# A change to a kernel

A Trainium2 kernel in Tile. Each change is traced through the code before it is run; then its result is given, and at the end why.

## The inputs

From the reference program:

~~~python
D_MODEL = 2048
BATCH = 1
SEQ = 128
DEPTH = 1
DEC_BATCH = 1
DEC_SEQ = 256
PAST_LEN = 128
GRID_W = 64
GLA_HEADS = 4
GLA_DK = 128
GLA_DV = 256
GLA_KEY_WIDTH = GLA_HEADS * GLA_DK
GLA_VAL_WIDTH = GLA_HEADS * GLA_DV
GLA_RANK = 16
GLA_TAU = 16.0
FOURIER_GROUPS = 4
FOURIER_GROUP_DIM = 256
FOURIER_WIDTH = FOURIER_GROUPS * FOURIER_GROUP_DIM
IN_COLS = 2 * GLA_KEY_WIDTH + 2 * GLA_VAL_WIDTH + 2 * GLA_RANK + FOURIER_WIDTH
FFN_HIDDEN = ((8 * D_MODEL + 3 * 256 - 1) // (3 * 256)) * 256
N_MOD = 6
EPS = 1e-6
kernel_name = "hybrid_gla_fnet_diffusion_step"
_drawn_inputs = setup_inputs
def setup_inputs(seed: int = 0) -> dict:
    key = jax.random.key(seed)
    ks = jax.random.split(key, 32)
    f32 = jnp.float32
    nrm = lambda i, shape, s: (jax.random.normal(ks[i], shape, f32) * s)
    gain = lambda i, shape: 1.0 + 0.05 * jax.random.normal(ks[i], shape, f32)
    st_shape = (DEC_BATCH, DEPTH, GLA_HEADS, GLA_DK, GLA_DV)
    return {
        'x_prompt': nrm(0, (BATCH, SEQ, D_MODEL), 1.0),
        'x_sample': nrm(1, (DEC_BATCH, DEC_SEQ, D_MODEL), 1.0),
        'state_gla_fwd': nrm(2, st_shape, 1.0),
        'state_gla_bwd': nrm(3, st_shape, 1.0),
        'c': nrm(4, (DEC_BATCH, D_MODEL), 1.0),
        'c_ctx': nrm(5, (D_MODEL,), 1.0),
        'w_ada': nrm(6, (DEPTH, D_MODEL, N_MOD * D_MODEL), D_MODEL ** -0.5),
        'b_ada': nrm(7, (DEPTH, N_MOD * D_MODEL), 0.02),
        'norm_pre_mix': gain(8, (DEPTH, D_MODEL)),
        'norm_post_mix': gain(9, (DEPTH, D_MODEL)),
        'norm_pre_ffn': gain(10, (DEPTH, D_MODEL)),
        'norm_post_ffn': gain(11, (DEPTH, D_MODEL)),
        'w_in': nrm(12, (DEPTH, D_MODEL, IN_COLS), D_MODEL ** -0.5),
        'w_a2_fwd': nrm(13, (DEPTH, GLA_RANK, GLA_KEY_WIDTH), GLA_RANK ** -0.5),
        'b_a_fwd': nrm(14, (DEPTH, GLA_KEY_WIDTH), 0.1),
        'w_a2_bwd': nrm(15, (DEPTH, GLA_RANK, GLA_KEY_WIDTH), GLA_RANK ** -0.5),
        'b_a_bwd': nrm(16, (DEPTH, GLA_KEY_WIDTH), 0.1),
        'gla_out_norm': gain(17, (DEPTH, GLA_HEADS, GLA_DV)),
        'w_br_gla': nrm(18, (DEPTH, GLA_VAL_WIDTH, D_MODEL), GLA_VAL_WIDTH ** -0.5),
        'w_br_four': nrm(19, (DEPTH, FOURIER_WIDTH, D_MODEL), FOURIER_WIDTH ** -0.5),
        'w_gate': nrm(20, (DEPTH, D_MODEL, 2 * D_MODEL), D_MODEL ** -0.5),
        'b_gate': nrm(21, (DEPTH, 2 * D_MODEL), 0.02),
        'w_out': nrm(22, (DEPTH, D_MODEL, D_MODEL), D_MODEL ** -0.5),
        'w_ffn_gate': nrm(23, (DEPTH, D_MODEL, FFN_HIDDEN), D_MODEL ** -0.5),
        'w_ffn_up': nrm(24, (DEPTH, D_MODEL, FFN_HIDDEN), D_MODEL ** -0.5),
        'w_ffn_down': nrm(25, (DEPTH, FFN_HIDDEN, D_MODEL), FFN_HIDDEN ** -0.5),
    }
def setup_inputs(seed=0):
    import zlib
    import numpy as np
    out = dict(_drawn_inputs(seed))
    spreads = {}
    factors = {'state_gla_fwd': 6.813, 'state_gla_bwd': 6.951, 'gla_out_norm': 3.031, 'b_gate': 8.0}
    for name, (base, spread) in spreads.items():
        noise = np.random.default_rng([zlib.crc32(name.encode()), seed]).standard_normal(out[name].shape)
        drawn = base * np.exp(spread * noise) if base else spread * noise
        out[name] = __import__('jax').numpy.asarray(drawn.astype(out[name].dtype))
    for name, factor in factors.items():
        out[name] = (out[name] * factor).astype(out[name].dtype)
    return out
~~~

## The kernel

This version passes the check below. Parts that the changes do not touch are left out, as marked.

~~~python
import math
from contextlib import ExitStack
import numpy as np
import concourse.bass as bass
import concourse.tile as tile
from concourse import mybir
from concourse._compat import with_exitstack
from concourse.masks import make_identity
F32 = mybir.dt.float32
F32R = mybir.dt.float32r
U32 = mybir.dt.uint32
U16 = mybir.dt.uint16
AF = mybir.ActivationFunctionType
ALU = mybir.AluOpType
PSUM = bass.MemoryType.PSUM
DRAM = bass.MemoryType.DRAM
ENG = mybir.EngineType
P = 128
D = 2048
KT = D // P
TC = 128
TL = 256
T = TC + TL
CH = 64
# ... lines 25 to 31 left out
FC = 4
NFC = FT // FC
G = 1024
# ... lines 35 to 54 left out
def _constants():
# ... lines 56 to 58 left out
    same = (j // CH) == (i // CH)
# ... lines 60 to 84 left out
    pt = {}
# ... lines 86 to 88 left out
        pt[n] = np.cos(ang) * sc, np.sin(ang) * sc
# ... lines 90 to 96 left out
def tile_step(ctx: ExitStack, tc: tile.TileContext, a, o):
    nc = tc.nc
    PE, ACT, DVE, POOL, SP = nc.tensor, nc.scalar, nc.vector, nc.gpsimd, nc.sync
    ctx.enter_context(nc.allow_non_contiguous_dma(reason="small column loads"))
    const = ctx.enter_context(tc.tile_pool(name="const", bufs=1))
    actp = ctx.enter_context(tc.tile_pool(name="actp", bufs=1))
    wp = ctx.enter_context(tc.tile_pool(name="wp", bufs=4))
# ... lines 104 to 110 left out
    ident = const.tile([P, P], F32, name="ident")
    make_identity(nc, ident)
    cols = const.tile([P, 6, KT], F32, name="cols_b")
    norms = const.tile([P, 4, KT], F32, name="norms")
    bgate = const.tile([P, 32], F32, name="bgate")
    gnorm = const.tile([P, 8], F32, name="gnorm")
    mods = const.tile([P, 6, KT, 2], F32, name="mods")
    bsc1 = const.tile([P, 2, KT], F32, name="bsc1")
    msx = const.tile([P, 3], F32, name="msx")
    coef = const.tile([P, 32], F32, name="coef")
    selr = const.tile([P, 64], F32, name="selr")
# ... lines 122 to 125 left out
        return tuple(actp.tile([P, KT, T], F32R, tag=f"A_{n}", name=f"A_{n}") for n in ("hi", "lo"))
    def alloc_r(t, name):
        return tuple(actp.tile([P, 8, T], F32R, tag=f"{t}_{n}", name=f"{name}_{n}") for n in ("hi", "lo"))
# ... lines 129 to 167 left out
    HEAD = 3
# ... lines 169 to 171 left out
    first = [two(a["w_" + kind], j) for kind, _, j in ffn_order[:HEAD]]
    srcs += [f[g] for g in range(2) for f in first]
    for kind, _, j in ffn_order[HEAD:]:
# ... lines 175 to 177 left out
    def load(raw=None):
        n, src = next(srcs, (0, None))
# ... lines 180 to 184 left out
                raw = wp.tile([P, G], F32, tag="raw", name="raw", bufs=2)
# ... lines 186 to 188 left out
    def fold(raw):
        ws = fold_in[0].tile([P, 2, 4, P], F32, tag="ws", name="ws", bufs=2)
# ... lines 191 to 195 left out
    def split(at=None, eng=DVE, hold=False, defer=None):
        if raws:
# ... lines 198 to 201 left out
            if kind == "p1":
                r0 = first_of.pop()
                ws = fold_in[0].tile([P, G], F32, tag="ws", name="ws")
# ... lines 205 to 230 left out
    def push(at=None, eng=DVE, hold=False):
# ... lines 232 to 243 left out
    def gemm(dst, w, x, kts, n=P, n0=0, k0=0, first=True, last=True):
# ... lines 245 to 250 left out
    def proj(pool, x, dst, side=None):
        p = pool.tile([P, T], F32, tag="mm", name="pmm")
# ... lines 253 to 289 left out
        for _ in range(n):
            PE.matmul(dst, ones, spad.rearrange("p a b -> p (a b)")[:, 0:T], start=True, stop=True)
    def rsqrt(dst, src, scale):
        ACT.activation(dst, src, AF.Sqrt, bias=eps_t[:, 0:1], scale=scale)
        DVE.reciprocal(dst, dst)
    def rows(pool, dst, r, bufs=2):
# ... lines 296 to 298 left out
        PE.matmul(dst, ones, dg, start=True, stop=True)
    hf_d = dram.tile([P, KT, T], F32, name="hf_d")
    hT = alloc_A()
    psm = ctx.enter_context(tc.tile_pool(name="psm", bufs=3, space=PSUM))
    pss = ctx.enter_context(tc.tile_pool(name="pss", bufs=5, space=PSUM))
    with ExitStack() as s:
        pa = s.enter_context(tc.tile_pool(name="pa", bufs=1))
        spad = pa.tile([P, KT, 32], F32, name="spad")
        POOL.memset(spad, 0.0)
        pb = s.enter_context(tc.tile_pool(name="pb", bufs=2))
# ... lines 309 to 362 left out
        pv = [psm.tile([P, 512], F32, tag="mm", name="pv") for _ in range(3)]
        pv += [pss.tile([P, 512], F32, tag="side", name="pv") for _ in range(3)]
        pgm = pss.tile([P, 512], F32, tag="side", name="pgm")
        pgv, pmod = pgm[:, 0:256], pgm[:, 256:264]
        px = pss.tile([P, T], F32, tag="side", name="px")
# ... lines 368 to 392 left out
        def flush(acc, first, dst=None):
            if first:
                DVE.tensor_copy(acc, px)
            else:
                DVE.tensor_add(dst if dst is not None else acc, acc, px)
        def xprod(u, kb, w):
            def mm():
                for j, (x_, w_) in enumerate(passes(w)):
                    PE.matmul(px, w_[:, u * P : (u + 1) * P], hT[x_][:, kb, :], start=j == 0, stop=j == 2)
            return mm, lambda dst=None: flush(xacc[u], kb == 0, dst)
        def lrprod(kb):
            def mm():
# ... lines 405 to 408 left out
            return mm, lambda dst=None: flush(lracc, kb == 0, dst)
# ... lines 410 to 412 left out
        qs = [pa.tile([P, T], F32, name=f"qsA{n}") for n in range(2)]
        for k in range(KT):
            sq = qs[k] if k < 2 else scr[:, 4 + k % 4, :]
            ACT.activation(sq, xn(k), AF.Square)
            if k >= 2:
                DVE.tensor_add(qs[k % 2], qs[k % 2], sq)
        warm(px, spad, 11)
        for t in range(3):
            for n, q in enumerate(qs):
# ... lines 422 to 428 left out
        DVE.tensor_scalar_add(bsc1[:, 0, :], cols[:, 1, :], 1.0)
        DVE.tensor_scalar_add(bsc1[:, 1, :], cols[:, 4, :], 1.0)
        gemv(0, range(KT // 2, KT))
        ev = pb.tile([P, 256], F32, tag="ev", name="ev")
        ACT.copy(ev, pgv)
        for t in range(3):
            PE.matmul(px[:, t * P : (t + 1) * P], r0[:, t : t + 1].to_broadcast([P, P]), ident, start=True, stop=True)
        rstd = pa.tile([P, T], F32, name="rstdA")
        prev = None
        for kb in range(KT):
# ... lines 439 to 443 left out
            if kb == KT - 1:
                load()
                pre = pb.tile([P, KT // 2, 256], F32, tag="slab", name="pre", bufs=5).rearrange("p a b -> p (a b)")
                for n in range(2):
                    load(pre[:, G * n : G * n + G])
# ... lines 449 to 465 left out
            xr = hf if kb else qs[0]
# ... lines 467 to 470 left out
            if kb:
                ev = pb.tile([P, 256], F32, tag="ev", name="ev")
                ACT.copy(ev, pgv)
# ... lines 474 to 478 left out
            for m in range(2):
                PE.matmul(
                    pm[:, 2 * m : 2 * m + 2], ev[:, m * P : (m + 1) * P], cst[:, 0:2], start=True, stop=True,
                )
            if kb == 0:
                for _ in range(6):
                    PE.matmul(pv[5][:, 0:P], ones, ones, start=True, stop=True)
            pe_x(1)
            DVE.tensor_scalar(
                mods[:, 1, kb, :], pm[:, 2:4], bsc1[:, 0, kb : kb + 1], norms[:, 0, kb : kb + 1],
                op0=ALU.add, op1=ALU.mult,
            )
            DVE.tensor_scalar_add(mods[:, 0, kb, :], pm[:, 0:2], cols[:, 0, kb : kb + 1])
            for lo, hi, c in segs:
                DVE.tensor_scalar(
                    hf[:, lo:hi], xr[:, lo:hi], mods[:, 1, kb, c : c + 1], mods[:, 0, kb, c : c + 1],
                    op0=ALU.mult, op1=ALU.add,
                )
                if kb == 0:
                    ACT.activation(
                        hT[0][:, kb, lo:hi], xr[:, lo:hi], AF.Identity,
                        bias=mods[:, 0, kb, c : c + 1], scale=mods[:, 1, kb, c : c + 1],
# ... lines 501 to 504 left out
            else:
                ACT.copy(rstd, px)
# ... lines 507 to 522 left out
        qk = actp.tile([P, 8, T], F32, tag="C_hi", name="qk")
# ... lines 524 to 530 left out
        for t in range(3):
            vprod(KT - 1, prev[0], range(3), (t,))
            if t < XU:
                mm, fl = xprod(t, KT - 1, prev[1])
                mm()
# ... lines 536 to 543 left out
    adap = ctx.enter_context(tc.tile_pool(name="adap", bufs=1))
    def ada_finish(m, half, pr, ev):
        ACT.copy(ev, pr)
        yield True
        pt = pss.tile([P, 2, P], F32, tag="side", name="ptm")
        for b in range(2):
            PE.transpose(pt[:, b, :], ev[:, b * P : (b + 1) * P], ident)
        src = pt.rearrange("p b (j r) -> p j b r", r=32)
        mh = mods[:, m, 8 * half : 8 * half + 8, :]
        for c in range(2):
            DVE.tensor_copy(mh[:, :, c].rearrange("p (j b) -> p j b", b=2), src[:, :, :, c])
        bc = lambda v: v[:, 8 * half : 8 * half + 8].unsqueeze(2).to_broadcast([P, 8, 2])
        DVE.tensor_add(mh, mh, bc(bsc1[:, 1, :] if m == 4 else cols[:, m, :]))
# ... lines 557 to 566 stand in the diff
                    if k == 0:
                        DVE.tensor_scalar_mul(acc[:, c, :], w, cond[:, k, c : c + 1])
                    else:
                        DVE.scalar_tensor_tensor(
# ... lines 571 to 614 stand in the diff
    wnr = pk.tile([P, 8, KT], F32, name="wnr")
    def gate_unit(i, side):
        def dst(p):
            g = pk.tile([P, T], F32, tag="gz", name="gz", bufs=2)
            ACT.activation(g, p, AF.Identity, bias=bgate[:, i : i + 1])
            SP.dma_start(gates_d[i], g)
        proj(psm, hT, dst, side)
    with ExitStack() as s:
        pg = s.enter_context(tc.tile_pool(name="pg", bufs=1))
        cg = actp.tile([P, 8 * T], F32R, tag="C_lo", name="cg")
        tri, a2, lr = cg[:, 0:512], cg[0:98, 768:1792], cg[0:98, 7 * T : 8 * T]
        part = pg.tile([P, 512], F32R, name="a2part")
        raw3 = [pg.tile([P, 768], F32, tag=t, name="raw3") for t in ("la", "lah", "lal")]
        SP.dma_start(raw3[0][:, 0:640], a["consts"][:, 0:640])
        SP.dma_start(raw3[0][:, 640:736], a["consts"][:, C_SEL3 : C_SEL3 + 96])
        for c in range(2):
            src = a["a2"][:, 512 * c : 512 * c + 512]
            for n in range(3):
                SP.dma_start(raw3[1 + c][32 * n : 32 * n + 32, 0:512], src[0:32])
            SP.dma_start(raw3[1 + c][96:98, 0:512], src[32:33].to_broadcast([2, 512]))
# ... lines 635 to 643 left out
        def gla():
            def split2(tags, src):
                out = [pg.tile([P, src.shape[1], src.shape[2]], F32R, tag=t, name="part") for t in tags]
                split_act(*out, src)
                return out
            def mm3(dst, w, x, first, last):
                for j, (wi, xi) in enumerate(((0, 0), (0, 1), (1, 0))):
                    PE.matmul(dst, w[wi], x[xi], start=first and j == 0, stop=last and j == 2)
            for h in range(NH):
                vh = [[v[:, t, h * DV : (h + 1) * DV] for v in vr] for t in range(3)]
                kr = pss.tile([P, 3, P], F32, tag="side", name="kr")
                for t in range(3):
                    PE.transpose(kr[:, t, :], kT[:, h, t * P : (t + 1) * P], ident)
                krs = pg.tile([P, 3, P], F32, tag="krs", name="krs")
                ACT.copy(krs, kr)
# ... lines 659 to 664 left out
                for d in range(2):
                    s0.append(pg.tile([P, 1, DV], F32, tag=f"s0{d}", name="s0"))
                    SP.dma_start(s0[d], a["s0"][d, h])
                if h == 0:
                    yield 2
                qin, kin, kcr, kout, dec = [], [], [], [], []
                z = [pss.tile([P, n, 2, P], F32, tag="side", name="z") for n in (2, 1)]
# ... lines 672 to 675 left out
                    )
                la = pg.tile([P, 3, 2, P], F32, tag="la", name="la")
                lap = [la[:, 0:2], la[:, 2:3]]
                for n in range(2):
                    ACT.activation(lap[n], z[n], AF.Abs)
                ACT.activation(la, la, AF.Exp, scale=-1.0)
                ACT.activation(la, la, AF.Ln, bias=1.0)
                for n in range(2):
                    DVE.scalar_tensor_tensor(lap[n], z[n], 0.0, lap[n], op0=ALU.min, op1=ALU.subtract)
# ... lines 685 to 691 stand in the diff
                    bT = pss.tile([P, T], F32, tag="side", name="bT")
                    for t in range(3):
                        for j, l in enumerate((lah, lal)):
                            PE.matmul(
                                bT[:, t * P : (t + 1) * P], l[:, t, d], tri[:, d * P : (d + 1) * P],
                                start=j == 0, stop=j == 1,
                            )
                    sx = pss.tile([P, 2, P], F32, tag="side", name="sx")
                    for j, l in enumerate((lah, lal)):
# ... lines 701 to 713 left out
                    last = 0 if d else CH - 1
                    tot = chunks(eb)[:, :, d, last : last + 1]
                    kc = pg.tile([P, 3, CH], F32, tag=f"kc{d}", name="kc")
                    DVE.tensor_mul(kc, chunks(ki)[:, :, d, :], tot.to_broadcast([P, 3, CH]))
                    dc = pg.tile([P, 1], F32, tag=f"dc{d}", name="dc")
                    c = 5 if d else 2
                    e0, e1 = c * CH + last, (c + 1 - 2 * d) * CH + last
# ... lines 721 to 726 left out
                    yield 1
                kp = [split2((f"koh{d}", f"kol{d}"), kout[d]) for d in range(2)]
                yield 2
                ats = []
                for d in range(2):
                    ats.append(pss.tile([P, 3, CH], F32, tag="side", name="at"))
# ... lines 733 to 735 left out
                cr = pss.tile([P, 3, CH], F32, tag="side", name="cr")
# ... lines 737 to 742 left out
                for c in range(2):
                    DVE.copy_predicated(
                        att[hf(c), :, c * CH : (c + 1) * CH],
                        mask[hf(c), 0:1, :].to_broadcast([CH, 3, CH]), ats[0][hf(c)],
                    )
                yield 2
# ... lines 749 to 755 left out
                DVE.copy_predicated(am, mask[:, 1:2, :].to_broadcast([P, 3, CH]), ats[1])
# ... lines 757 to 759 left out
                for d in range(2):
                    ACT.copy(att[hf(d), :, (1 - d) * CH : (2 - d) * CH], cr[hf(d)])
                for d in range(2):
                    q2 = chunks(qin[d])[:, 1:3, 1 - d, :]
                    DVE.tensor_mul(q2, q2, dec[d][0][:, 1:3, :].to_broadcast([P, 2, CH]))
                yield 1
# ... lines 766 to 768 left out
                yield 2
# ... lines 770 to 775 left out
                for d in range(2):
                    for n in range(2):
                        t = n * (1 + d)
                        dl = pss.tile([P, DV], F32, tag="side", name="dl")
                        mm3(dl, [k[:, n, :] for k in kp[d]], vh[t], True, True)
                        new = pg.tile([P, 1, DV], F32, tag=f"S{d}{n}", name="S")
                        if n == 0:
                            ACT.copy(new[:, 0, :], dl)
                            SP.dma_start(o["s"][d, h], new)
# ... lines 785 to 789 left out
                yield 0
                for t in range(3):
                    po = pss.tile([P, DV], F32, tag="side", name="po")
# ... lines 793 to 797 left out
                    ACT.copy(on(t, h), po.rearrange("p (a b) -> p a b", a=2))
                    junk = pg.tile([P, DV], F32, tag="krs", name="junk")
                    ACT.activation(junk, po, AF.Square, accum_out=ss[:, t, h : h + 1])
                    yield 3
# ... lines 802 to 804 left out
            for t in range(3):
# ... lines 806 to 808 left out
                yield 2
        def keep(t, i):
            return lambda p: ACT.copy(t[:, i, :], p)
        proj(psm, hT, keep(qk, QK[0]))
        plr = pss.tile([P, T], F32, tag="side", name="plr")
        PE.matmul(plr[0:96, :], raw3[0][:, 640:736], qk[:, 7, :], start=True, stop=True)
        ACT.copy(lr[0:96], plr[0:96, :])
# ... lines 816 to 819 left out
        for c in range(2):
            dst = a2.rearrange("p (h d j) -> p d h j", d=2, j=P)[:, c]
            raw, up = (x.rearrange("p (h j) -> p h j", j=P) for x in (raw3[1 + c][0:98, 0:512], part[0:98]))
            ACT.copy(up, raw)
# ... lines 824 to 826 left out
        def side():
            while True:
                rate[0] = next(gl, 2)
                next(ada, None)
                yield
        sd = side()
        for i in QK[1:]:
            proj(psm, hT, keep(qk, i), sd)
        for i in range(GF):
            gate_unit(i, sd)
        for _ in gl:
            pass
    four_d = dram.tile([KT, P, T], F32, name="four_d")
    with ExitStack() as s:
# ... lines 841 to 843 left out
        SP.dma_start(cd, a["consts"][:, C_CR:NC])
# ... lines 845 to 851 left out
        fx = actp.tile([P, 2, 4, T], F32, tag="C_lo", name="fx")
        def fetch(b):
            POOL.dma_start(fx[:, b % 2], hf_d[:, 4 * b : 4 * b + 4, :])
        fetch(0)
        fetch(1)
        xe = pxe.tile([P, KT, 2, HT], F32R, name="xe")
        xo = alloc_r("B", "xo")
        wn4 = pxe.tile([P, G], F32, tag="ws", name="wn4")[:, 0 : 32 * KT].rearrange("p (k c) -> p k c", c=32)
# ... lines 860 to 862 left out
        bnp = pss.tile([P, HT], F32, tag="side", name="bnp")
        def parts_of(b):
# ... lines 865 to 873 left out
            if b < 2:
                fetch(b + 2)
        def folding():
            for b in range(4):
                parts_of(b)
                if b == 3:
                    ACT.copy(bn, bnp)
                yield
        fl = folding()
        def side():
            while True:
                next(fl, None)
                next(ada, None)
                yield
        sd = side()
        rate[0] = 1
        for i in range(GF, FO0):
            gate_unit(i, sd)
        cl = actp.tile([P, 6 * pw + HT], F32R, tag="C_lo", name="edT")
# ... lines 893 to 897 left out
        def dft():
# ... lines 899 to 904 left out
            for g in range(4):
                while done[0] < g + 1:
                    yield
                fe, fd = fs[g]
                xc = [pf_.tile([P, 2, 2, P], F32, tag=f"xc{m}", name="xc") for m in range(2)]
                px = pss.tile([P, 2, 129], F32, tag="side", name="px")
                cb = D_CB + 129 * g
                for t, (p0, m) in enumerate(((0, P), (P, HC + 1))):
                    PE.matmul(px[0:m, t], fe[:, p0 : p0 + m], cd[:, D_CE : D_CE + 129], start=True, stop=False)
                    PE.matmul(px[0:m, t], bn[:, p0 : p0 + m], cd[:, cb : cb + 129], start=False, stop=True)
                py = pss.tile([P, 2, P], F32, tag="side", name="py")
                for t, (p0, m) in enumerate(((0, HL - 2), (HL - 2, HC - 2))):
                    PE.matmul(py[0:m, t], fd[:, p0 : p0 + m], cd[:, D_CS : D_CS + P], start=True, stop=True)
                for t, m in enumerate((P, HC + 1)):
                    ACT.copy(xc[0][0:m, t], px[0:m, t, 0:P].unsqueeze(1).to_broadcast([m, 2, P]))
                    ACT.copy(nyq[0:m, t, g : g + 65 : 32], px[0:m, t, P : P + 1].to_broadcast([m, 3]))
                for t, m in enumerate((HL - 2, HC - 2)):
                    ACT.copy(xc[1][0:m, t], py[0:m, t].unsqueeze(1).to_broadcast([m, 2, P]))
                yield
                off = (P - 32 * g) % P
                rot = [x.rearrange("p t r c -> p t (r c)") for x in xc]
                for m, (x, part) in enumerate(((eT, even), (dT, odd))):
                    pp = pss.tile([P, HT], F32, tag="side", name="pp")
                    part(pp, lambda k, n: rot[m][0:n, k, off : off + P])
                    split_act(x[g][:, 0:HT], x[g][:, HT:], pp)
                yield
            pn = pss.tile([P, HT], F32, tag="side", name="pn")
            even(pn, lambda k, n: nyq[0:n, k, :])
            ACT.copy(pnr, pn)
            DVE.tensor_sub(pnr[64:96], pn[64:96], pnr[64:96].bitcast(F32))
            yield
        df = dft()
        def side():
            while True:
                next(df, None)
# ... lines 940 to 946 stand in the diff
            if kh == 0:
                pfo = [psm.tile([P, 2 * n], F32, tag="mm", name="pfo") for n in (HT, HO)]
                fs[g] = [pf_.tile([P, n], F32, tag=f"fs{j}", name="fs") for j, n in enumerate((HT, HO))]
            for j, n in enumerate((HT, HO)):
                w, p = grab(), pfo[j]
                for k in range(8):
                    x = xo[kh][:, k, :] if j else xe[:, 8 * kh + k].rearrange("p a c -> p (a c)")
                    c = slice(k * P, (k + 1) * P)
                    PE.matmul(p, w[0][:, c], x[:, 0 : 2 * n], start=kh == k == 0, stop=False)
                    PE.matmul(p[:, 0:n], w[1][:, c], x[:, 0:n], start=False, stop=kh == 1 and k == 7)
                if kh:
                    f = fs[g][j]
                    ACT.copy(f, p[:, n : 2 * n])
# ... lines 960 to 968 left out
        def nyq_weights():
            n = D // 2
            for h in range(2):
                wr = pc.tile([P, n], F32, tag="ws", name="wr", bufs=2)
                POOL.memset(wr, 0.0)
                for g in range(4):
                    src = a["w_br_four"][8 * h : 8 * h + 8, 32 * g : 32 * g + 1, (2 * g + 1) * P : (2 * g + 2) * P]
                    SP.dma_start(
                        wr[g : g + 65 : 32, :].rearrange("p (i c) -> p i c", c=P),
                        src.rearrange("i p c -> p i c").to_broadcast([3, 8, P]),
                    )
                    if g % 2:
                        yield
                w = wn[:, n * h : n * h + n]
                ACT.copy(w, wr)
                DVE.tensor_sub(w[32:64], wr[32:64], w[32:64].bitcast(F32))
                yield
# ... lines 986 to 988 left out
        def gate_of():
            u = next(gorder, None)
            if u is not None:
                b, i = u
                g = pc.tile([P, T], F32, tag="gate", name="gate", bufs=4)
                SP.dma_start(g, gates_d[i + (16 if b == "b" else 0)])
                y = None
                if b == "a":
                    y = pc.tile([P, T], F32, tag="yb", name="yb", bufs=4)
                    SP.dma_start(y, four_d[i])
                gates[u] = g, y
                raw_gates.append(g)
            if raw_gates and (u is None or len(raw_gates) > 1):
                g = raw_gates.pop(0)
                ACT.activation(g, g, AF.Sigmoid)
        def gcol(p, i):
            pt = pss.tile([P, T], F32, tag="side", name="pt")
            for t in range(3):
                PE.transpose(pt[:, t * P : (t + 1) * P], on(t, i // 2)[:, i % 2, :], ident)
            g = pc.tile([P, T], F32, tag="gs", name="gs")
            ACT.activation(g, p, AF.Silu)
            DVE.scalar_tensor_tensor(g, g, gnorm[:, i : i + 1], pt, op0=ALU.mult, op1=ALU.mult)
            split_act(oT[0][:, i, :], oT[1][:, i, :], g)
        def four(i):
# ... lines 1013 to 1015 left out
            for m, x in enumerate((eT, dT)):
                pf = (pss if m else psm).tile([P, 512], F32, tag="side" if m else "mm", name="pf")
# ... lines 1018 to 1023 left out
                ACT.copy(d[:, m], pf[:, HT : 2 * HT])
                DVE.tensor_add(d[:, m], d[:, m], pf[:, 0:HT])
            g, _ = gates.pop(("b", i))
# ... lines 1027 to 1033 left out
            SP.dma_start(four_d[i], y)
            settle()
        def side():
            while True:
                next(df, None)
                for _ in range(2):
                    next(nw, None)
                next(ada, None)
                yield
        sd = side()
        rate[0] = 0
        mT, late = None, []
        for b, i in mix_order:
            if b == "o":
                g = i % 2
                if g == 0:
                    po = psm.tile([P, T], F32, tag="mm", name="pmm")
                gemm(po, grab(hold=True), hT, 8, k0=8 * g, first=g == 0, last=g == 1)
# ... lines 1052 to 1060 left out
            else:
                if mT is None:
                    mT = alloc_A()
                p = psm.tile([P, T], F32, tag="mm", name="pmm")
# ... lines 1065 to 1069 left out
                if late:
                    split_act(*late.pop())
                late.append((mT[0][:, i, :], mT[1][:, i, :], y))
                rate[0] = int(i % 2 or i > 10)
                step(sd)
            gate_of()
        split_act(*late.pop())
    mid.close()
    mg32, _ = halves("B")
    x1, x1t = halves("C")
    with ExitStack() as s:
# ... lines 1081 to 1083 left out
        )
        ep = [pe.tile([P, 512], F32, name=f"ep{n}", bufs=1) for n in range(6)]
        pd_stack = s.enter_context(ExitStack())
        pd = pd_stack.enter_context(tc.tile_pool(name="pd", bufs=2))
        for q in range(4):
            SP.dma_start(
                x1t[q // 2][:, 4 * (q % 2) : 4 * (q % 2) + 4, :], a["xT"][:, 4 * q : 4 * q + 4, :],
            )
        ACT.activation(tmp1, eps_t, AF.Sqrt)
# ... lines 1093 to 1099 stand in the diff
            ACT.activation(sq, src, AF.Square)
            return None if first else sq
        def wout(p, i):
            sq0 = add_sq(qs[0], p, i == 0)
            for lo, hi, c in segs:
                ACT.mul(mg32(i)[:, lo:hi], p[:, lo:hi], mods[:, 2, i, c : c + 1])
            sq2 = add_sq(qs[2], mg32(i), i == 0)
            if i == 0:
                DVE.tensor_mul(qs[1], mg32(i), x1(i))
            else:
                DVE.tensor_add(qs[0], qs[0], sq0)
                pr = pd.tile([P, T], F32, tag="pr", name="pr")
                DVE.tensor_mul(pr, mg32(i), x1(i))
                DVE.tensor_add(qs[1], qs[1], pr)
                DVE.tensor_add(qs[2], qs[2], sq2)
        def wout_last(p, i):
            sq0, sq2 = (pd.tile([P, T], F32, tag="sq", name="sq") for _ in range(2))
            pr = pd.tile([P, T], F32, tag="pr", name="pr")
            ACT.activation(sq0, p, AF.Square)
            for lo, hi, c in segs:
# ... lines 1120 to 1126 stand in the diff
        for i in range(KT):
            p = psm.tile([P, T], F32, tag="mm", name="pmm")
            for g in range(2):
                n = 2 * i + g - 2 * KT
                if n < -6:
                    w = grab()
                else:
                    w = take()
                    if raw2 is None:
                        raw2 = adap.tile([P, 2, G], F32, tag="adacc", name="raw2")
# ... lines 1137 to 1141 left out
                    if -4 <= n <= -2:
                        split(spare_h.get(n, spare_w))
# ... lines 1144 to 1147 left out
                gemm(p, w, mT, 8, k0=8 * g, first=g == 0, last=g == 1)
                if g:
                    if i < KT - 1:
                        wout(p, i)
                    else:
                        last3 = wout_last(p, i)
                step(ada)
                step(by_pe)
            if i == KT - 4:
# ... lines 1157 to 1163 stand in the diff
                    PE.matmul(
                        dst[:, t, :], x[:, t * P : (t + 1) * P], ones[:, 0:64], start=n == 0, stop=n == len(src) - 1,
                    )
        r = pd.tile([P, 2, 3], F32, name="r12", bufs=1)
        u = pd.tile([P, 2, 3], F32, name="u12", bufs=1)
        prow, prow2 = (pss.tile([P, T], F32, tag="side", name="prow") for _ in range(2))
        def rows2(dst, n):
            for t in range(3):
                PE.matmul(
                    dst[:, t * P : (t + 1) * P], r[:, n, t : t + 1].to_broadcast([P, P]), ident, start=True, stop=True,
                )
        hp = [psm.tile([P, T], F32, tag="mm", name="pmm") for _ in range(HEAD - 1)]
# ... lines 1176 to 1191 stand in the diff
        DVE.tensor_add(u[:, 1, :], u[:, 1, :], S12[:, 0, :, 0])
        DVE.scalar_tensor_tensor(u[:, 0, :], u[:, 1, :], 2.0 / D, r[:, 0, :], op0=ALU.mult, op1=ALU.mult)
        DVE.tensor_add(u[:, 0, :], u[:, 0, :], msx)
        t1s = {}
        def res_m(k):
            t1s[k] = pd.tile([P, T], F32, tag="t1", name="t1", bufs=3)
            DVE.tensor_mul(t1s[k], mg32(k), prow)
# ... lines 1199 to 1205 stand in the diff
        narrow_warm(4)
        for k in range(2):
            if k:
                res_m(k)
            res_a(k)
        h2 = alloc_A()
        zt = [pss.tile([P, T], F32, tag="side", name="z") for _ in range(2)]
        zx = psm.tile([P, T], F32, tag="mm", name="zx")
        fused = (0, 9, 12)
        def z_of(k, lo):
            return zx if lo else zt[k % 2]
        def res_b(k):
            z = zt[k % 2]
            if k in fused:
                for lo, hi, c in segs:
                    z = z_of(k, lo)
                    DVE.scalar_tensor_tensor(
                        z[:, lo:hi], x1(k)[:, lo:hi], mods[:, 4, k, c : c + 1], prow2[:, lo:hi],
                        op0=ALU.mult, op1=ALU.mult,
                    )
                    ACT.activation(h2[0][:, k, lo:hi], z[:, lo:hi], AF.Identity, bias=mods[:, 3, k, c : c + 1])
            else:
                DVE.tensor_mul(z, x1(k), prow2)
                for lo, hi, c in segs:
                    ACT.activation(
                        z[:, lo:hi], z[:, lo:hi], AF.Identity,
                        bias=mods[:, 3, k, c : c + 1], scale=mods[:, 4, k, c : c + 1],
                    )
                ACT.copy(h2[0][:, k, :], z)
        def res_c(k):
            z = zt[k % 2]
            if k in fused:
                for lo, hi, c in segs:
                    z = z_of(k, lo)
                    DVE.scalar_tensor_tensor(
                        h2[1][:, k, lo:hi], z[:, lo:hi], mods[:, 3, k, c : c + 1], h2[0][:, k, lo:hi].bitcast(F32),
# ... lines 1242 to 1245 left out
        for k in range(KT + 1):
# ... lines 1247 to 1251 left out
                if n < KT:
                    res_m(n)
                    res_a(n)
            if k:
                if k % 8 == 1:
                    hw = [take() for _ in range(HEAD)]
                for j, m in ((0, 0), (1, 0), (0, 1)):
                    for u in range(HEAD):
                        PE.matmul(
# ... lines 1261 to 1266 stand in the diff
        split()
        x1_d = dram.tile([P, KT, T], F32, name="x1_d")
        for q in range(2):
            SP.dma_start(x1_d[:, 8 * q : 8 * q + 8, :], x1t[q])
        pd_stack.close()
        pf = s.enter_context(tc.tile_pool(name="pf", bufs=1))
        slots = [t[:, n, :] for t, k in (
            (actp.tile([P, 3, G], F32, tag="C_hi", name="u012"), 3), (actp.tile([P, 3, G], F32, tag="C_lo", name="u345"), 3),
            (adap.tile([P, 2, G], F32, tag="adacc", name="u67"), 2),
        ) for n in range(k)]
        spare = pf.tile([P, G], F32, name="spare")
        lraw = actp.tile([P, 3, G], F32, tag="B_hi", name="lraw")
        left = actp.tile([P, 3, G], F32R, tag="B_lo", name="left")
# ... lines 1280 to 1284 left out
        def d_tiles():
            if dt:
                return
            w = actp.tile([P, 3, G], F32, tag="B_hi", name="dw")
# ... lines 1289 to 1297 left out
        def Hx(t, k0):
            return [x[:, k0 : k0 + 8, t * P : (t + 1) * P] for x in h2]
        S1, S2, S4 = (s_tiles[2 * n : 2 * n + 2] for n in range(3))
        S3 = Hx(2, 0)
        pend, now = [], []
        def left_sums():
# ... lines 1304 to 1308 left out
            def parts(dst, src):
                return [lambda: ACT.copy(dst[0], src), lambda: sub(dst[1], src, f(dst[0]))]
            ops = [lambda: add(r1, h21[1], h22[1]), lambda: add(r1, r1, h21[0]), lambda: add(r1, r1, h22[0])]
            ops += [lambda: sub(r2, r1, h11[1]), lambda: sub(r2, r2, h11[0])]
            ops += parts(S1, r1)
# ... lines 1314 to 1321 left out
        for c in range(1, NFC):
            d = c - 1
            if c < LAST:
                after = {("B", 3): 4, ("E", 0): 5, ("E", 1): "DA", ("E", 2): "DB", ("E", 3): "DC", ("G", 0): "DE", ("G", 1): "DF"}
                after.update({("G", 2): "DG", ("G", 3): "DH", ("H", 0): 6, ("H", 2): 7})
            else:
                after = {("E", i): i for i in range(4)}
                after["G", 3] = 4
            for kinds in ("A", "B", "CE", "FG", "H"):
                for i in range(4):
                    for k in kinds:
                        steps.append((k, c, i))
                        x = after.get((k, i))
                        if x is not None:
# ... lines 1336 to 1339 left out
        def gu_src(kind, c, half, i):
            return a["w_" + kind][FC * c : FC * c + FC, half, :, 256 * i : 256 * i + 256].rearrange("n p x -> p n x")
        def src_of(kind, c, i):
            if kind[0] == "D":
                return down_src(c, *{"D": (i // 2, i % 2), "DA": (0, 0), "DB": (1, 0), "DC": (1, 1), "DG": (0, 1)}[kind])
            return gu_src(*{"A": ("u", c, 0), "B": ("g", c, 0), "C": ("g", c, 1), "G": ("u", c, 1)}[kind], i)
        STREAM = ("C", "G", "D", "DC", "DG")
# ... lines 1347 to 1349 left out
        for _, src in srcs:
# ... lines 1351 to 1362 left out
        out_now = [sum(e[3] is not None for e in entries)]
# ... lines 1364 to 1369 left out
        def load_more(kept=1):
            while pairs and out_now[0] < 3:
                e, src = pairs.pop(0)
                n_raw[0] += 1
                if n_raw[0] % 3:
                    e[3] = wp.tile([P, G], F32, tag="raw", name="raw", bufs=2)
                else:
                    e[3] = pf.tile([P, G], F32, tag="raw", name="raw")
                SP.dma_start(e[3] if e[0] == "R" else fold_of(e[0], e[3]), src)
                out_now[0] += 1
            while kept and resident:
# ... lines 1381 to 1385 left out
                SP.dma_start(fold_of(kind, slots[k]), src_of(kind, c, i))
# ... lines 1387 to 1391 left out
        def settle_pend(n=3):
            for _ in range(n):
                if pend:
                    pend.pop(0)()
        def split_next():
# ... lines 1397 to 1403 left out
            hi, lo = (wp.tile([P, G], F32R, tag=t, name=t, bufs=4) for t in ("whi", "wlo"))
            ACT.copy(hi, src)
# ... lines 1406 to 1413 left out
            elif k == "G":
# ... lines 1415 to 1418 left out
            if raw is not None:
# ... lines 1420 to 1433 left out
        def ada_last():
            m = 5
            acc, wt = (adap.tile([P, 2, 512], F32, tag="adaw", name=n, bufs=2) for n in ("acc5", "w5"))
            for q in range(4):
# ... lines 1438 to 1451 left out
                prt = psm.tile([P, 2, P], F32, tag="mm", name="pr")
                pr, pt = prt[:, 0, :], prt[:, 1, :]
# ... lines 1454 to 1459 left out
                ev = acc[:, 0, 0:P]
# ... lines 1461 to 1463 left out
                mh = mods[:, m, 4 * q : 4 * q + 4, :]
                DVE.tensor_copy(mh, pt.rearrange("p (j r) -> p j r", r=32)[:, :, 0:2])
                bc = lambda v: v[:, 4 * q : 4 * q + 4].unsqueeze(2).to_broadcast([P, 4, 2])
# ... lines 1467 to 1482 left out
            p = psm.tile([P, T], F32, tag="mm", name="pmm")
# ... lines 1484 to 1506 left out
        pgu = [pss.tile([P, 512], F32, tag="side", name="pgu") for _ in range(5)]
# ... lines 1508 to 1519 left out
        def evict(c, kind):
            B = banks(c)
# ... lines 1522 to 1541 left out
        def turn_hid(dst, t, pool, tag):
            pt = pool.tile([P, FC, P], F32, tag=tag, name="ptr")
# ... lines 1544 to 1550 left out
        def apart(src, mid, dst):
# ... lines 1552 to 1602 left out
            w = [adap.tile([P, 2, 512], F32, tag="adaw", name="back", bufs=2) for _ in range(2)]
# ... lines 1604 to 1627 left out
        rate[0] = 1.0
# ... lines 1629 to 1632 left out
        for kind, c, i in steps:
# ... lines 1634 to 1637 left out
                x1b = actp.tile([P, KT, T], F32, tag="A_hi", name="x1b")
# ... lines 1639 to 1692 left out
                        d_bank[n] = psm.tile([P, 512], F32, tag="mm", name="pds")
# ... lines 1694 to 1698 left out
            else:
# ... lines 1700 to 1703 left out
                B = banks(c)
# ... lines 1705 to 1768 left out
        bk = [pss.tile([P, 512], F32, tag="side", name="bk") for _ in range(5)]
        bk += [psm.tile([P, 512], F32, tag="mm", name="bk") for _ in range(3)]
# ... lines 1771 to 1917 left out
~~~

## The check

Each version is built for the chip and then run in the instruction-level simulator with its race detector on. The run must end, and the outputs must be finite and agree with the reference within bounds. A version can fail by a data race, a semaphore race, a deadlock, NaN or inf, wrong values, a read of memory that it has not written, or a refusal by the build. The simulator fills memory that was never written with NaN and refuses most reads of bytes that still belong to an earlier tile. Tile gives a tile its slot at its first write; tiles of one tag take their slots in the order in which the code first writes them, while other ready work may be reordered; a deadlock over slots is found when the kernel is built.

## Change 1, to the kernel above

~~~diff
--- before.py
+++ after.py
@@ -557,10 +557,26 @@
         w1 = {2: 1, 4: 2, 5: 3}.get(m)
         if w1 is not None:
             DVE.tensor_mul(mh, mh, bc(norms[:, w1, :]))
-    def ada_rest(blocks):
-        for m, half in blocks:
+    def ada_sums(pr, acc, first, last):
+        for c in range(2):
+            for j in range(4):
+                PE.matmul(
+                    pr[32 * j : 32 * j + 32, :], selr[:, 32 * c : 32 * c + 32],
+                    acc[:, c, j * 256 : (j + 1) * 256], start=first and c == 0, stop=last and c == 1,
+                )
+    def ada_products(pr, cpad, k, w, first, last):
+        for j in range(4):
+            PE.matmul(
+                pr[32 * j : 32 * j + 32, :], cpad[:, k, :], w[j // 2][:, 256 * (j % 2) : 256 * (j % 2) + 256],
+                start=first, stop=last,
+            )
+    KV, KG = 9, 13
+    last_acc = []
+    def ada_rest():
+        for m, half in ((2, 0), (2, 1), (3, 0), (3, 1), (4, 0), (4, 1)):
             acc = adap.tile([P, 2, 1024], F32, tag="adacc", name="adacc")
-            for k in range(KT):
+            part = (m, half) == (4, 1)
+            for k in range(KV if part else KT):
                 w = adap.tile([P, 1024], F32, tag="adaw", name="adaw", bufs=2)
                 SP.dma_start(w, a["w_ada"][m - 2, half, k])
                 for c in range(2):
@@ -571,44 +587,59 @@
                             acc[:, c, :], w, cond[:, k, c : c + 1], acc[:, c, :], op0=ALU.mult, op1=ALU.add,
                         )
                     yield c and k == KT - 1
+            if part:
+                last_acc.append(acc)
+                return
             yield True
             if m == 4:
                 yield True
             pr = pss.tile([P, 256], F32, tag="side", name="pr")
-            for c in range(2):
-                for j in range(4):
-                    PE.matmul(
-                        pr[32 * j : 32 * j + 32, :], selr[:, 32 * c : 32 * c + 32],
-                        acc[:, c, j * 256 : (j + 1) * 256], start=c == 0, stop=c == 1,
-                    )
-            yield from ada_finish(m, half, pr, acc[:, 0, 0:256])
-    def ada_pe(pool, cpad, ev, m, half, apart):
-        def fetch(k0):
-            ws = []
-            for n, t in enumerate(("hid_hi", "hid_lo", "S0", "S1")):
-                ws.append(pool.tile([P, G], F32, tag=t, name="adax", bufs=1))
-                SP.dma_start(ws[n], a["w_ada"][m - 2, half, k0 + n])
-            return ws
-        pr = None
-        for k0 in range(0, KT, 4):
-            ws = fetch(k0)
-            for _ in range(apart):
-                yield
-            if pr is None:
-                pr = pss.tile([P, 256], F32, tag="side", name="pr")
-            for n, w in enumerate(ws):
-                for j in range(4):
-                    PE.matmul(
-                        pr[32 * j : 32 * j + 32, :], cpad[:, k0 + n, :], w[:, j * 256 : (j + 1) * 256],
-                        start=k0 + n == 0, stop=k0 + n == KT - 1,
-                    )
-        yield from ada_finish(m, half, pr, ev)
+            ada_sums(pr, acc, True, True)
+            ev = acc[:, 0, 0:256]
+            ACT.copy(ev, pr)
+            yield True
+            pt = pss.tile([P, 2, P], F32, tag="side", name="ptm")
+            for b in range(2):
+                PE.transpose(pt[:, b, :], ev[:, b * P : (b + 1) * P], ident)
+            ada_finish(m, half, pt)
+    def ada_finish(m, half, pt):
+        src = pt.rearrange("p b (j r) -> p j b r", r=32)
+        mh = mods[:, m, 8 * half : 8 * half + 8, :]
+        for c in range(2):
+            DVE.tensor_copy(mh[:, :, c].rearrange("p (j b) -> p j b", b=2), src[:, :, :, c])
+        bc = lambda v: v[:, 8 * half : 8 * half + 8].unsqueeze(2).to_broadcast([P, 8, 2])
+        DVE.tensor_add(mh, mh, bc(bsc1[:, 1, :] if m == 4 else cols[:, m, :]))
+        w1 = {2: 1, 4: 2, 5: 3}.get(m)
+        if w1 is not None:
+            DVE.tensor_mul(mh, mh, bc(norms[:, w1, :]))
+    def ada_pe(pool, ep, cpad, evs):
+        src = a["w_ada"][2, 1]
+        group, late = [], []
+        for n, t in enumerate(("hid_hi", "hid_lo", "S0", "S1")):
+            w = pool.tile([P, G], F32, tag=t, name="adax", bufs=1)
+            group.append([w[:, 0 : G // 2], w[:, G // 2 : G]])
+            SP.dma_start(w, src[KV + n])
+            yield
+        for n in range(KT - KG):
+            late.append(ep[2 * n : 2 * n + 2])
+            for j in range(2):
+                SP.dma_start(late[n][j], src[KG + n, :, 512 * j : 512 * j + 512])
+            yield
+        while not last_acc:
+            yield
+        yield
+        pr = pss.tile([P, 256], F32, tag="side", name="pr")
+        for n, w in enumerate(group):
+            ada_products(pr, cpad, KV + n, w, n == 0, False)
+        ada_sums(pr, last_acc[0], False, True)
+        ACT.copy(evs[0], pr)
+        last_acc.append(late)
     gates_d = dram.tile([32, P, T], F32, name="gates_d")
     qT, kT = qk[:, 0:4, :], qk[:, 4:8, :]
     def on(t, h):
         return qk[:, h:8:4, t * P : (t + 1) * P]
     rate = [1.0]
-    ada_gen = ada_rest([(m, half) for m in (2, 3, 4) for half in range(2)][:-1])
+    ada_gen = ada_rest()
     ada = meted(ada_gen, rate)
     mid = ctx.enter_context(ExitStack())
     pk = mid.enter_context(tc.tile_pool(name="pk", bufs=1))
@@ -685,7 +716,7 @@
                 lah, lal = (pg.tile([P, 3, 2, P], F32R, tag=t, name=t) for t in ("lah", "lal"))
                 split_act(lah, lal, la)
                 yield 1
-                yield 3
+                yield 3 + h % 2
                 if h == 0:
                     yield 2
                 for d in range(2):
@@ -940,7 +971,7 @@
                 next(ada, None)
                 yield
         sd = side()
-        rate[0] = 2.25
+        rate[0] = 2.5
         for i in range(FO0, 32):
             gate_unit(i, sd)
             g, kh = divmod(i - FO0, 2)
@@ -1093,7 +1124,8 @@
         cpad = pd.tile([P, KT, 32], F32, name="cpad", bufs=1)
         POOL.memset(cpad, 0.0)
         ACT.copy(cpad[:, :, 0:2], cond)
-        by_pe = ada_pe(pe, cpad, pd.tile([P, 256], F32, name="evp", bufs=1), 4, 1, 6)
+        evs = [pd.tile([P, 256], F32, name=f"evp{n}", bufs=1) for n in range(2)]
+        by_pe = ada_pe(pe, ep, cpad, evs)
         qs = [pd.tile([P, T], F32, tag=f"qs{n}", name="qs", bufs=1) for n in range(3)]
         def add_sq(total, src, first):
             sq = total if first else pd.tile([P, T], F32, tag="sq", name="sq")
@@ -1120,7 +1152,7 @@
                 ACT.mul(mg32(i)[:, lo:hi], p[:, lo:hi], mods[:, 2, i, c : c + 1])
             ACT.activation(sq2, mg32(i), AF.Square)
             return sq0, pr, sq2
-        rate[0] = 1.35
+        rate[0] = 1.75
         spare_h = {-4: ((pe, "hid_hi", 1), (pe, "hid_lo", 1)), -2: ((pe, "S0", 1), (pe, "S1", 1))}
         spare_w = ((adap, "adaw", 2), (adap, "adaw", 2))
         raw2 = None
@@ -1157,7 +1189,13 @@
                 for gen in (ada_gen, by_pe):
                     for _ in gen:
                         pass
-        E0, S0, S12 = (pss.tile([P, 2, 3, 64], F32, tag="side", name="pst") for _ in range(3))
+        E0, SB, S12 = (pss.tile([P, 512], F32, tag="side", name="pst") for _ in range(3))
+        E0, S0 = (x[:, 0:192].rearrange("p (t c) -> p t c", t=3) for x in (E0, SB))
+        S12 = S12[:, 0:384].rearrange("p (n t c) -> p n t c", n=2, t=3)
+        prm = SB[:, 256:512]
+        late_ada = last_acc[1]
+        def late_products(n):
+            ada_products(prm, cpad, KG + n, late_ada[n], n == 0, n == KT - KG - 1)
         def wide_sum(dst, *src):
             for t in range(3):
                 for n, x in enumerate(src):
@@ -1176,16 +1214,17 @@
         def narrow_warm(n):
             for _ in range(n):
                 PE.matmul(hp[-2][:, 0:P], ones, ones, start=True, stop=True)
-        wide_sum(E0[:, 0], qs[0])
-        wide_sum(S0[:, 0], last3[0])
-        narrow_warm(4)
-        DVE.tensor_copy(u[:, 0, :], E0[:, 0, :, 0])
+        wide_sum(E0, qs[0])
+        wide_sum(S0, last3[0])
+        late_products(0)
+        late_products(1)
+        DVE.tensor_copy(u[:, 0, :], E0[:, :, 0])
         DVE.tensor_mul(last3[1], mg32(KT - 1), x1(KT - 1))
         for n in (1, 2):
             DVE.tensor_add(qs[n], qs[n], last3[n])
             wide_sum(S12[:, n - 1], qs[n])
             if n == 1:
-                DVE.tensor_add(u[:, 0, :], u[:, 0, :], S0[:, 0, :, 0])
+                DVE.tensor_add(u[:, 0, :], u[:, 0, :], S0[:, :, 0])
         rsqrt(r[:, 0, :], u[:, 0, :], 1.0 / D)
         rows2(prow, 0)
         DVE.scalar_tensor_tensor(u[:, 1, :], S12[:, 1, :, 0], 0.5, r[:, 0, :], op0=ALU.mult, op1=ALU.mult)
@@ -1199,7 +1238,7 @@
         def res_a(k):
             (POOL if k else DVE).tensor_add(x1(k), t1s.pop(k), x1(k))
         hp.insert(0, pss.tile([P, T], F32, tag="side", name="pmm"))
-        narrow_warm(2)
+        late_products(2)
         res_m(0)
         rsqrt(r[:, 1, :], u[:, 0, :], 1.0)
         rows2(prow2, 1)
@@ -1261,6 +1300,14 @@
                             hp[u], hw[u][j][:, ((k - 1) % 8) * P : ((k - 1) % 8 + 1) * P], h2[m][:, k - 1, :],
                             start=k == 1 and j == m == 0, stop=k == KT and m == 1,
                         )
+            if k == 3:
+                ACT.copy(evs[1], prm)
+            if k == 5:
+                ptm = prm.rearrange("p (b c) -> p b c", b=2)
+                for b in range(2):
+                    for n, ev in enumerate(evs):
+                        PE.matmul(ptm[:, b, :], ev[:, b * P : (b + 1) * P], ident, start=n == 0, stop=n == 1)
+                ada_finish(4, 1, ptm)
             if k in (9, 12):
                 split(None, POOL)
                 load()
~~~

### Trace

1. The diff, hunk by hunk.
 - `ada_rest` hunk: adds `ada_sums`, `ada_products`, `KV, KG = 9, 13`, `last_acc`, and a block list that now ends in a partial (4, 1).
 - Next hunk: `ada_finish` becomes a plain three-argument function. `ada_pe` loads four rows into `hid_hi`, `hid_lo`, `S0`, `S1` and three into `ep`, then writes `evs[0]`.
 - Rates change: `3 + h % 2`, 2.5, 1.75.
 - `evs` is two `[P, 256]` tiles in `pd`.
 - Statistics hunk: E0, SB and S12 become full-bank tiles. `prm = SB[:, 256:512]` shares SB's bank with S0.
 - `late_products(0..2)` replaces two `narrow_warm` calls.
 - Loop hunk: at k == 3 `prm` is copied out; at k == 5 it is rewritten with transposed sums and `ada_finish(4, 1, ptm)` runs.

2. Coverage of the contraction. `range(KV if part else KT)` gives rows 0..8 to the VectorE sum. `group` holds KV+n = 9..12, and `late` holds KG+n = 13..15 because KT - KG = 3. Together that is 16 rows, each once. The source `a["w_ada"][2, 1]` is m - 2 = 2, half 1. `ep` has six tiles, and n = 0, 1, 2 take pairs 0:2, 2:4 and 4:6. In `ada_products`, j = 3 reads `w[1][:, 256:512]`, which is columns 768:1024. `ada_sums` uses columns 768:1024 for the same j, so the layouts agree.

3. Accumulation in `pr`. At n = 0 every j starts on its own 32-partition strip; n = 1..3 do not start; `ada_sums(pr, last_acc[0], False, True)` adds with start False and stops at c == 1. The Trainium skill's PSUM page says a starting matmul clears bits over the bank but only on the quadrants it writes. So the four strips do not disturb each other, and the later ones add.

4. Generator order. Can `last_acc[1]` be missing or misplaced? At i = 12 the loop drains `ada_gen` first, which appends acc, then `by_pe`, whose `while not last_acc` can then end, and which appends `late`. So index 0 is acc and index 1 is `late`, whichever of the two ran ahead. `return` inside `ada_rest` simply ends it.

5. Slot reuse around the drain. `raw2` takes tag `adacc` when n = 2i + g - 32 reaches -6, that is i = 13, g = 0. The last read of acc is emitted by i = 12. `spare_h` uses the `hid`/`S` tags from n = -4, also after the group's reads. Does something else overwrite `ep` between its DMA and `late_products(2)`? No printed line does; other uses of `ep` are among lines left out, and nothing is rested on them.

6. The name `ada_finish`. The older generator of that name remains above, but the later `def` rebinds it before any call runs. Both printed calls pass three arguments. `ada_last` does its own finishing.

7. Bank SB. `wide_sum(S0, last3[0])` starts three column groups, each complete at once. Then `late_products(0)` starts in columns 256:512, clearing bits also over S0's columns, but S0 needs no further addition and data is kept. `late_products(1)` and `(2)` add. Between them PE writes S12, prow and hp, which are other banks. Could `late_products(0)` run ahead of the S0 sums, whose input comes later, letting an S0 start clear prm's bits? Both write one tile's bank from TensorE, and Tile keeps such a pair in queue order. That closes it.

8. Engine overlap on SB. VectorE's `u[:, 0, :] += S0[:, :, 0]` reads while prm's group is still open. Tile orders two engines' accesses of the same bank within a tensor, so `late_products(2)` waits for the read and `ACT.copy(evs[1], prm)` for the matmuls. The copy precedes the ptm overwrite by the same tracking.

9. ptm. For b = 0, n = 0 starts and n = 1 adds; b = 1 then starts, clearing b = 0's bits after that group is complete. Each product is `ev.T @ ident`, so the result is the transposed sum of both partial vectors. `ada_finish` reads `pt.rearrange("p b (j r) -> p j b r", r=32)`: 128 = 4 × 32, as before. `evs[0]` was written by `by_pe`, `evs[1]` at k == 3.

10. Who reads mods[:, 4, 8:16]? `res_b` for k ≥ 8, whose calls are in lines left out. The finish is emitted at k == 5. mods[:, 4, 0:8] comes from block (4, 0), emitted by the drain. The writes at k == 5 do not overlap bytes used for k < 8. Printed lines show no earlier read.

11. PSUM slots, tag `side`, five. Tiles are E0, SB, S12, prow, prow2, hp[0], zt[0], zt[1]. Formerly E0, S0 and S12 all died before the loop, leaving prow, prow2, hp[0] and two zt: exactly five. Now SB lives through k == 5, which makes six. Is this a cycle? One of hp[0] or zt[1] waits for SB's release. That release needs the copy of prm, the ptm matmuls and VectorE's copies of ptm into mods. Their inputs are `ep`, `cpad`, both `evs` and `ident`; none comes from h2, zt or hp. No new `side` tile is first written among them.

12. The remaining question is engine order: the ptm matmuls stand behind hp matmuls in the code. Those blocked on a slot are not ready, and ready work may be moved ahead, so ptm can be issued, SB freed, and the sixth tile placed. The wait ends; only overlap suffers.

13. `psm`, three slots: hp's two tiles plus zx, as before. `hp[-2]` names the same psm tile before and after the insert, and the remaining `narrow_warm(4)` writes it.

14. Rates. mods[:, 2] still comes from the first two blocks, and the printed rates only rise, so it is not later than before. `pr` and `ptm` inside the recurrence are short-lived. `evs` adds 1 KiB to `pd`, whose total cannot be formed here.

15. Weighing: no wrong index, unwritten read or lost accumulation bit appears. The riskiest new access is prm held in SB across the loop, with six `side` tiles for five slots; its release depends on nothing that is waiting. The forecast is a pass, with slot deadlock the main residual risk.

Verdict before the run: it passes the check (chance of passing: 75 in 100).

### Result

The version deadlocked.

~~~text
DeadlockException: Deadlock detected!
Tile u012_9287 (needed by I-9488, InstDMACopy from kernel.py::1433) is waiting for a slot of tag 'C_hi' of pool 'actp' (bufs=1); all of that tag's slots are held by Chi_7598.
Tile u345_9288 (needed by I-9416, InstDMACopy from kernel.py::1433) is waiting for a slot of tag 'C_lo' of pool 'actp' (bufs=1); all of that tag's slots are held by Clo_7599.
Tile w5_9752 (needed by I-9753, InstDMACopy from kernel.py::1487) is waiting for a slot of tag 'adaw' of pool 'adap' (bufs=2); all of that tag's slots are held by whi_8805, wlo_8806.
Tile raw_9221 (needed by I-9222, InstDMACopy from kernel.py::186) is waiting for a slot of tag 'raw' (without tag= or offset=, a tile's tag is its name) of pool 'wp' (bufs=2); all of that tag's slots are held by raw_8885, raw_9163.
Tile pmm_8961 (needed by I-9002, InstMatmult from kernel.py::1299) is waiting for a slot of tag 'side' of pool 'pss' (bufs=5); all of that tag's slots are held by prow_8923, prow_8924, pst_8919, z_8983, z_8984.
Tile x1b_16892 (needed by I-16893, InstDMACopy from kernel.py::1687) is waiting for a slot of tag 'A_hi' of pool 'actp' (bufs=1); all of that tag's slots are held by A_hi_8981.
If the tiles on a line above must be live at the same time, raise bufs= for their tag or give some of them another tag.
  line 1955, in kernel: with _tile.TileContext(nc) as tc:
~~~

## Trying a fix

The `side` line of the message shows all five slots held by `prow_8923`, `prow_8924`, `pst_8919`, `z_8983` and `z_8984`, while `pmm_8961`, which is `hp[0]`, waits at its first matmul, I-9002, at k == 1. `E0` and `S12` are finished by then, so `pst_8919` is `SB`. Change 1 keeps it alive for `prm` until the `if k == 5:` block. The two `z` tiles and both `prow` tiles serve the loop itself. Step 12 expected the `ptm` matmuls to pass the blocked `hp` matmuls; the run shows that `SB` was not freed, though the message names no edge that holds them. The other lines are likely downstream. A repair must finish with `SB` before the code first writes `hp[0]`. The end of k == 0 does so without another bank.

~~~diff
--- before.py
+++ after.py
@@ -1301,7 +1301,6 @@
                             start=k == 1 and j == m == 0, stop=k == KT and m == 1,
                         )
-            if k == 3:
+            if k == 0:
                 ACT.copy(evs[1], prm)
-            if k == 5:
                 ptm = prm.rearrange("p (b c) -> p b c", b=2)
                 for b in range(2):
~~~

The copy of `prm`, the `ptm` matmuls and `ada_finish` now precede the first matmul into `hp[0]`. Their inputs all come from earlier code, so `SB` can be released and `hp[0]` can take its slot; `E0` and `S12` leave two slots for the `z` tiles. The rows of `mods` for k of 8 and more are ready sooner. What remains is a left-out line in the loop or a second fault that the deadlock hid, in values or in a race. Chance of passing: 84 in 100.

The patched version passed the check.

The run confirms that finishing with `SB` at k == 0, before the code's first write of `hp[0]`, ends the deadlock; it was not run on a chip. The patch cures the fault and keeps the late products in `SB`. It gives up only the placing of the finish among the loop's matmuls, at k == 3 and k == 5. "A repair must finish with `SB`" is too strong: by the same rule any placing of `prm` that leaves no sixth `side` tile live at the first write of `hp[0]` would end this wait too.

## Why change 1 failed

The deciding rule, from the check's description and the message, is that a tile gets its slot at its first write, and that this write waits while all of the tag's slots are held. Permission to reorder ready work does not promise that the releasing instructions go first. In the kernel before the change `E0`, `S0` and `S12` were last read before the loop, so `hp[0]` always found a slot among the five.

On a chip. The build stops while the instructions are being ordered, so no program exists and nothing reaches a chip.

The trace in hindsight. Step 11 counted correctly: "Now SB lives through k == 5, which makes six." Step 12 then dismissed it: "Those blocked on a slot are not ready, and ready work may be moved ahead, so ptm can be issued". It took a permission to reorder as a guarantee that a TensorE instruction at k == 5 passes blocked TensorE instructions from k == 1. Nothing printed promises that, and the patched version passes once the code no longer depends on it. Step 11's test that no input comes from h2, zt or hp covered data only, not the place in TensorE's order. Step 15 repeats the error where it says of `prm` in `SB` that "its release depends on nothing that is waiting". What held the `ptm` matmuls back is named by no run.

Step 7 is also wrong in saying that hp is written between `late_products(1)` and `late_products(2)`: the only printed `narrow_warm(4)` left comes after `late_products(2)`. That slip does not affect the result. The patched version still shares SB's bank between `S0` and `prm`; its pass shows only that the order built was sound.

To carry over. When a change lengthens the life of a tile in a full tag, in PSUM or SBUF, count the live tiles at each first write, and treat it as a deadlock risk if any instruction that the release needs stands later in the code than the first write that needs the slot. Do not count on reordering to break that wait.
